# A change to a kernel

A Trainium2 kernel in raw Bass. Each change is traced through the code before it is run; then its result is given, and at the end why.

## The inputs

From the reference program:

~~~python
D_MODEL = 1024
BATCH = 1
SEQ = 128
DEPTH = 2
DEC_BATCH = 1
DEC_SEQ = 512
PAST_LEN = 128
GRID_W = 64
WIN_H = 8
WIN_W = 16
H_A = 8
HD_A = 64
A_WIDTH = H_A * HD_A
H_B = 4
HD_B = 128
B_WIDTH = H_B * HD_B
D_FF = 2816
N_MOD = 9
CHUNK = 128
Q_BLOCK = 128
ROPE_THETA = 10000.0
EPS = 1e-6
IN_COLS = 3 * A_WIDTH + 4 * B_WIDTH + 4 * H_B + 2 * D_MODEL
kernel_name = "hybrid_natten_mlstm_diffusion_step"
_drawn_inputs = setup_inputs
def setup_inputs(seed: int = 0) -> dict:
    key = jax.random.key(seed)
    ks = jax.random.split(key, 32)
    nrm = lambda k, shape, s=1.0: jax.random.normal(k, shape, jnp.float32) * s
    b_gates = jnp.concatenate([
        nrm(ks[24], (DEPTH, H_B), 0.1),
        3.0 + nrm(ks[25], (DEPTH, H_B), 0.5),
        nrm(ks[26], (DEPTH, H_B), 0.1),
        3.0 + nrm(ks[27], (DEPTH, H_B), 0.5)], axis=-1)
    return {
        "x_prompt": nrm(ks[0], (BATCH, SEQ, D_MODEL)),
        "x_sample": nrm(ks[1], (DEC_BATCH, DEC_SEQ, D_MODEL)),
        "cache_k": nrm(ks[2], (DEC_BATCH, DEPTH, PAST_LEN, H_A, HD_A)),
        "cache_v": nrm(ks[3], (DEC_BATCH, DEPTH, PAST_LEN, H_A, HD_A)),
        "state_C": nrm(ks[4], (DEC_BATCH, DEPTH, 2, H_B, HD_B, HD_B), 0.1),
        "state_n": nrm(ks[5], (DEC_BATCH, DEPTH, 2, H_B, HD_B), 0.3),
        "state_m": nrm(ks[6], (DEC_BATCH, DEPTH, 2, H_B), 0.5),
        "c": nrm(ks[7], (DEC_BATCH, D_MODEL)),
        "c_ctx": nrm(ks[8], (D_MODEL,)),
        "w_ada": nrm(ks[9], (DEPTH, D_MODEL, N_MOD * D_MODEL), D_MODEL ** -0.5),
        "b_ada": nrm(ks[10], (DEPTH, N_MOD * D_MODEL), 0.02),
        "g_norm": 1.0 + nrm(ks[11], (DEPTH, 3, D_MODEL), 0.05),
        "w_up1": nrm(ks[12], (DEPTH, D_MODEL, 2 * D_FF), D_MODEL ** -0.5),
        "w_dn1": nrm(ks[13], (DEPTH, D_FF, D_MODEL), D_FF ** -0.5),
        "w_in": nrm(ks[14], (DEPTH, D_MODEL, IN_COLS), D_MODEL ** -0.5),
        "b_gates": b_gates,
        "g_qn": 1.0 + nrm(ks[15], (DEPTH, HD_A), 0.05),
        "g_kn": 1.0 + nrm(ks[16], (DEPTH, HD_A), 0.05),
        "rpb": nrm(ks[17], (DEPTH, H_A, 2 * WIN_H - 1, 2 * WIN_W - 1), 0.1),
        "g_hn": 1.0 + nrm(ks[18], (DEPTH, B_WIDTH), 0.05),
        "w_pa": nrm(ks[19], (DEPTH, A_WIDTH, D_MODEL), A_WIDTH ** -0.5),
        "w_pb": nrm(ks[20], (DEPTH, B_WIDTH, D_MODEL), B_WIDTH ** -0.5),
        "w_o": nrm(ks[21], (DEPTH, D_MODEL, D_MODEL), D_MODEL ** -0.5),
        "w_up2": nrm(ks[22], (DEPTH, D_MODEL, 2 * D_FF), D_MODEL ** -0.5),
        "w_dn2": nrm(ks[23], (DEPTH, D_FF, D_MODEL), D_FF ** -0.5),
    }
def setup_inputs(seed=0):
    import zlib
    import numpy as np
    out = dict(_drawn_inputs(seed))
    spreads = {}
    factors = {'state_C': 4.77, 'state_n': 4.484, 'state_m': 8.0, 'g_qn': 8.0, 'rpb': 8.0, 'g_hn': 4.675}
    for name, (base, spread) in spreads.items():
        noise = np.random.default_rng([zlib.crc32(name.encode()), seed]).standard_normal(out[name].shape)
        drawn = base * np.exp(spread * noise) if base else spread * noise
        out[name] = __import__('jax').numpy.asarray(drawn.astype(out[name].dtype))
    for name, factor in factors.items():
        out[name] = (out[name] * factor).astype(out[name].dtype)
    return out
~~~

## The kernel

This version passes the check below. Parts that the changes do not touch are left out, as marked.

~~~python
from contextlib import ExitStack
import concourse.bass as bass
from concourse import mybir
F32 = mybir.dt.float32
F32R = mybir.dt.float32r
ACT = mybir.ActivationFunctionType
ALU = mybir.AluOpType
AX_X = mybir.AxisListType.X
P = 128
D_MODEL = 1024
KT = D_MODEL // P
DEPTH = 2
GRID_W = 64
NLAT = 512
NCTX = 128
NTOK = NLAT + NCTX
ROWS = NLAT // GRID_W
H_A, HD_A = 8, 64
H_B, HD_B = 4, 128
D_FF = 2816
N_MOD = 9
EPS = 1e-6
# ... lines 23 to 25 left out
CH = NTOK // P
LCH = NLAT // P
FF_PARTS = (8, 8, 6)
assert sum(FF_PARTS) * P == D_FF
VW = HD_B + 1
ROWP = 36
FROW = 64
QB_KEY = (0, 64, 192, 256)
QB_KIND = (0, 1, 1, 2)
WIN = 256
NUNIT = H_A * CH
C_ID, C_BO, C_ON, C_ROT, C_MASK, C_RESET = 0, 128, 256, 384, 512, 768
C_EPS = C_RESET + NTOK
C_ONE = C_EPS + 1
N_CONST = C_ONE + 1
P_GQK, P_GHN, P_BG, P_M0 = 0, 2, 6, 7
N_PAR = 8
ROW_STEPS, ROW_ABS, ROW_M = 18, 1, 8
NUM_FWD, NUM_BWD = 9, 10
NUM_STEPS = H_B * (NUM_FWD + NUM_BWD)
JOBS = N_MOD // 3
JOB_W = 3 * D_MODEL
JOB_PARTS = JOB_W // 1024
JOB_T = JOB_W // P
FFN_PAIRS = D_FF // P + 3 * KT // 2
INA_PAIRS, INB_PAIRS, OB_PAIRS, Y_PAIRS, O_PAIRS = 6, 6, 2, 2 * KT, KT // 2
MIX_PAIRS = INA_PAIRS + INB_PAIRS + OB_PAIRS + Y_PAIRS + O_PAIRS
PAIRS = 2 * FFN_PAIRS + MIX_PAIRS
SPLITS = (PAIRS + 1, PAIRS)
BUF = PAIRS // 2
X_UPD = 2 * 3 * KT + KT
X_IN = 16
H_TILES = 4 * KT
def build(nc, io):
    with ExitStack() as ctx:
        def sb(name, shape, dt=F32):
            return ctx.enter_context(nc.sbuf_tensor(name, shape, dt))
        def sem(name):
            return ctx.enter_context(nc.semaphore(name))
# ... lines 65 to 74 left out
        par = sb("par", [P, N_PAR])
        cond = sb("cond", [P, KT, 2])
        job_par = sb("job_par", [P, JOBS * DEPTH * (JOB_T + KT)])
        mod = sb("mod", [P, N_MOD * KT, 2])
        mod_a = sb("mod_a", [P, 3, KT, 2])
        gate = sb("gate", [P, 3, KT, 2])
        stat = sb("stat", [P, 3, NUNIT])
        small = sb("small", [P, 80])
        eps = const[:, C_EPS:C_EPS + 1]
        def area(at, *shape):
            n = 1
            for s in shape:
                n *= s
            a = pool[:, at:at + n]
            if len(shape) == 2:
                return a.rearrange("p (a b) -> p a b", b=shape[1])
            if len(shape) == 3:
                return a.rearrange("p (a b c) -> p a b c", b=shape[1], c=shape[2])
            return a
        hx, sq, rstd = area(0, 2, NTOK), area(2 * NTOK, 2, NTOK), area(4 * NTOK, NTOK)
        sg, gt, ssum = area(5 * NTOK, 2, NTOK), area(7 * NTOK, 2, NTOK), area(9 * NTOK, NTOK)
        ada_acc, ada_w = area(6400, 2, JOB_W), area(6400 + 2 * JOB_W, JOB_PARTS, 1024)
        qkv = area(0, 12, NTOK)
        att = area(8 * NTOK, CH, H_A * HD_A)
        v_tok = area(7680, 8, 512)
        cache_v, cache_k = area(11776, 512), area(12288, 4, P)
        bias = area(12800, 6, 384)
        s_neg, p_att, p_t = area(15104, 2, 384), area(15872, 2, 384), area(16640, 2, 384)
        qsq, qrs = area(15104, 2, NTOK), area(16384, 1024)
        wt, st, hnum = area(5120, NTOK), area(5760, NTOK), area(6400, CH, VW)
        c_out = area(7045, 2, VW)
        v_aug = area(7680, CH, H_B, VW)
        k_tok = area(10260, CH, 512)
        cos, sin = area(10260, NTOK), area(10900, NLAT)
        hb = area(12820, CH, 512)
        num, kw = area(15380, CH, VW), area(16025, CH, P)
        col = area(16665, 4, CH * ROWP)
        row_gate, row_m_rel = area(17408, NTOK), area(18048, NTOK)
        row_exp, row_lf, row_b, row_m = (area(12820 + i * NTOK, NTOK) for i in range(4))
        row_g, row_a, row_w = area(15380, NTOK), area(16020, NTOK), area(18688, NTOK)
        rtmp = area(12820, 2, NLAT)
        c_seq = [area(17408, LCH, VW), area(18688, LCH, VW)]
        hsq = area(10260, CH, 512)
        ob_sig, y = area(0, H_B, NTOK), area(2560, KT, NTOK)
        br_sig, ty = area(7680, 2, NTOK), area(8960, 2, NTOK)
        hbt = area(10260, 2, 512)
        ident, one = const[:, C_ID:C_ID + P], const[:, C_ONE:C_ONE + 1]
        head_ones, mean_ones = const[:, C_BO:C_BO + P], const[:, C_ON:C_ON + P]
# ... lines 123 to 128 left out
        bank = [ctx.enter_context(nc.psum_tensor(f"pair{b}", [P, 3, 512], F32)) for b in range(2)]
        m1 = ctx.enter_context(nc.psum_tensor("m1", [P, 512], F32))
        m2 = ctx.enter_context(nc.psum_tensor("m2", [P, 512], F32))
        pa, pb = bank
        def piece1(b):
            return bank[b][:, 0:2, 0:T1]
        def piece2(b):
            return bank[b][:, 2, :].rearrange("p (a b) -> p a b", b=T2)
        def by_column(ap):
            return ap.rearrange("p (c r) -> p r c", r=ROWS)
        def by_row(ap):
            return ap.rearrange("p (r c) -> p r c", c=GRID_W)
        const_in = sem("const_in")
        par_in = sem("par_in")
        x_upd = sem("x_upd")
        landed = [sem("landed0"), sem("landed1")]
        raw_free = [sem("raw_free0"), sem("raw_free1")]
        hi_ready = [sem("hi_ready0"), sem("hi_ready1")]
        lo_ready = [sem("lo_ready0"), sem("lo_ready1")]
        strip_done = [sem("strip_done0"), sem("strip_done1")]
        taken = [sem("taken0"), sem("taken1")]
        cond_ready = sem("cond_ready")
        ada_in = [sem(f"ada_in{j}") for j in range(JOB_PARTS)]
        ada_step = sem("ada_step")
        acc_zeroed, ada_summed, mods = sem("acc_zeroed"), sem("ada_summed"), sem("mods")
        sq_ready, ssum_step, ms_done = sem("sq_ready"), sem("ssum_step"), sem("ms_done")
        ln_done, rstd_ready = sem("ln_done"), sem("rstd_ready")
        h_scaled, h_hi_ready, h_lo_ready = (sem(s) for s in ("h_scaled", "h_hi_ready", "h_lo_ready"))
        cache_in = sem("cache_in")
        silu_done, g_hi_ready, g_lo_ready = (sem(s) for s in ("silu_done", "g_hi_ready", "g_lo_ready"))
        gate_taken = sem("gate_taken")
        qsq_ready, qss_done, qln_done, qrs_ready, qk_normed = (sem(s) for s in ("qsq_ready", "qss_done", "qln_done", "qrs_ready", "qk_normed"))
        vt_done, vt_taken = sem("vt_done"), sem("vt_taken")
        bias_in = [sem("bias_in0"), sem("bias_in1")]
        s_done, s_taken, p_ready, pt_done, pt_taken = (sem(s) for s in ("s_done", "s_taken", "p_ready", "pt_done", "pt_taken"))
        pv_done, rinv_ready, att_ready = sem("pv_done"), sem("rinv_ready"), sem("att_ready")
        at_done, at_hi, at_lo = sem("at_done"), sem("at_hi"), sem("at_lo")
        kv_out, rope_in = sem("kv_out"), sem("rope_in")
        gq = sem("gq")
        rot_done, rope_step = sem("rot_done"), sem("rope_step")
        kt_done, kt_taken, va_done, va_taken, ones_set = (sem(s) for s in ("kt_done", "kt_taken", "va_done", "va_taken", "ones_set"))
        row_step, row_act = sem("row_step"), sem("row_act")
# ... lines 171 to 181 left out
        INA = FFN_PAIRS
        INB = INA + INA_PAIRS
        OB = INB + INB_PAIRS
        YS = OB + OB_PAIRS
        OS = YS + Y_PAIRS
        F2 = OS + O_PAIRS
        def fills(l, pair):
            return l * BUF + pair // 2 + 1
        def filled(l, pair):
            return l * PAIRS + pair + 2
        def ada_steps(l, j):
            return l * (JOBS * KT) + (j + 1) * KT
        def row_of(n):
            return 32 * (n % 2) + n // 2
        def steps_before(l, n):
            return l * NUM_STEPS + (n // 2) * (NUM_FWD + NUM_BWD) + (n % 2) * NUM_FWD
        def at_views(dst, c):
            src = pa[:, c % 2, :]
            if c == LCH:
                return src.rearrange("p (f t) -> p f t", f=4), dst[:, 0:4, NLAT:NTOK]
            w = GRID_W // LCH
            return (src.rearrange("p (f c r) -> p f c r", f=4, r=ROWS),
                    dst[:, 0:4, 0:NLAT].rearrange("p f (r c) -> p f c r", r=ROWS)[:, :, c * w:(c + 1) * w, :])
        settled = sem("settled")
        def settle(eng):
            eng.sem_inc(settled, 1)
        block = ctx.enter_context(nc.Block())
        @block.sync
        def _(sp):
            for s in range(2):
                sp.sem_inc(raw_free[s], 1)
            def load(s, l, use, src):
                sp.wait_ge(raw_free[s], l * SPLITS[s] + use + 1)
                sp.dma_start(w_raw[:, s, 0:src.shape[-1]], src).then_inc(landed[s], 16)
            def stream(l, pairs, use, src):
                with sp.Fori(0, pairs) as i:
                    for s in range(2):
                        load(s, l, use[s] + i, src[l, bass.ds(i * 2 + s, 1), :, :].rearrange("a p n -> p (a n)"))
            def ada(n, at):
                for j in range(JOB_PARTS):
                    sp.wait_ge(ada_step, n * JOB_PARTS + (j + 1))
                    sp.dma_start(ada_w[:, j:j + 1, :], io["w_ada"][bass.ds(at, 1), :, j * 1024:(j + 1) * 1024]
                                 .rearrange("a p n -> p a n")).then_inc(ada_in[j], 16)
            def ffn(l, use, up, dn, dn_last, jobs):
                for f, n in enumerate(FF_PARTS):
                    first = sum(FF_PARTS[:f])
                    part, before = up[:, 2 * first:2 * (first + n)], [u + first + 4 * f for u in use]
                    if f < len(jobs):
                        with sp.Fori(0, KT) as i:
                            for s in range(2):
                                load(s, l, before[s] + i, part[l, bass.ds(i * 2 + s, 1), :, :]
                                     .rearrange("a p n -> p (a n)"))
                            ada(i + ada_steps(l, jobs[f]), i + (l * (JOBS * KT) + jobs[f] * KT))
                    else:
                        stream(l, n, before, part)
                    src = dn[:, f * KT:(f + 1) * KT] if f < 2 else dn_last
                    stream(l, KT // 2, [u + first + n + 4 * f for u in use], src)
            with sp.Fori(0, KT) as i:
                ada(i, i + (DEPTH * JOBS - 1) * KT)
            with sp.Fori(0, DEPTH) as l:
                ffn(l, (0, 0), io["up1"], io["dn1a"], io["dn1b"], (0, 1))
                stream(l, INA_PAIRS, (INA, INA), io["w_in"][:, 0:12])
                load(0, l, INB, io["wg"][bass.ds(l, 1)].rearrange("a p n -> p (a n)"))
                for s in range(2):
                    load(s, l, INB + 1 - s, io["w_in"][bass.ds(l, 1), 12 + s].rearrange("a p n -> p (a n)"))
                sp.wait_ge(h_lo_ready, l * H_TILES + KT + 1)
                sp.wait_ge(mods, l * (3 * JOBS) + 9)
                for h in range(H_A):
                    if h >= 2:
                        sp.wait_ge(s_taken, l * NUNIT + (h - 1) * CH)
                    sp.dma_start(bias[:, 3 * (h % 2):3 * (h % 2) + 3, :],
                                 io["bias"][bass.ds(l, 1), h].rearrange("a p k n -> p (a k) n")
                                 ).then_inc(bias_in[h % 2], 16)
                with sp.Fori(1, INB_PAIRS) as i:
                    for s in range(2):
                        load(s, l, INB + 1 - s + i,
                             io["w_in"][l, bass.ds(i * 2 + 12 + s, 1), :, :].rearrange("a p n -> p (a n)"))
                stream(l, OB_PAIRS, (OB + 1, OB), io["w_in"][:, 24:28])
                with sp.Fori(0, KT) as d:
                    for s in range(2):
                        load(s, l, d * 2 + (YS + 1 - s),
# ... lines 263 to 266 left out
                stream(l, O_PAIRS, (OS + 1, OS), io["w_o"])
                sp.wait_ge(ht_lo, (l + 1) * CH)
                settle(sp)
                ffn(l, (F2 + 1, F2), io["up2"], io["dn2a"], io["dn2b"], (2,))
            sp.wait_ge(x_upd, X_IN + DEPTH * X_UPD)
            sp.dma_start(io["y"], x[:]).then_inc(out_done, 16)
            sp.wait_ge(out_done, 16)
            sp.wait_ge(kv_out, DEPTH * 32)
            sp.wait_ge(cout_out, DEPTH * 8 * 16)
            sp.wait_ge(m_out, DEPTH * 32)
        @block.gpsimd
        def _(po):
            def split_lo(s, l, n):
                po.wait_ge(hi_ready[s], l * SPLITS[s] + n + 1)
                nc.gpsimd.tensor_tensor(w_lo[:, s, :], w_raw[:, s, :], w_hi[:, s, :].bitcast(F32),
                                        ALU.subtract).then_inc(lo_ready[s], 1)
                po.wait_ge(lo_ready[s], l * SPLITS[s] + n + 1)
                po.sem_inc(raw_free[s], 1)
            with po.Fori(0, DEPTH) as l:
                with po.Fori(0, INB) as i:
                    for s in range(2):
                        split_lo(s, l, i)
                split_lo(0, l, INB)
                po.wait_ge(qk_normed, (l + 1) * 8)
                settle(po)
                po.dma_start(io["new_k"][bass.ds(l, 1)].rearrange("a p f t -> p (a f) t"),
                             qkv[:, 4:8, NLAT:NTOK]).then_inc(kv_out, 16)
                po.wait_ge(taken[1], fills(l, INB - 1) + 1)
                settle(po)
                po.dma_start(io["new_v"][bass.ds(l, 1)].rearrange("a p f t -> p (a f) t"),
                             qkv[:, 8:12, NLAT:NTOK]).then_inc(kv_out, 16)
                for s in range(2):
                    split_lo(s, l, INB + 1 - s)
                po.wait_ge(at_done, (l + 1) * CH)
                settle(po)
                po.dma_start(pool[:, 10260:10260 + NTOK + NLAT], io["rope"]).then_inc(rope_in, 16)
                with po.Fori(1, INB_PAIRS) as i:
                    for s in range(2):
                        split_lo(s, l, i + INB + 1 - s)
                for s in range(2):
                    split_lo(s, l, OB + 1 - s)
                po.wait_ge(row_step, l * ROW_STEPS + ROW_M)
                settle(po)
                po.dma_start(io["new_m"][bass.ds(l, 1), 0].rearrange("a h o -> (a h) o"),
                             row_m[0:H_B, NTOK - 1:NTOK]).then_inc(m_out, 16)
                po.dma_start(io["new_m"][bass.ds(l, 1), 1].rearrange("a h o -> (a h) o"),
                             row_m[32:32 + H_B, NLAT:NLAT + 1]).then_inc(m_out, 16)
                for n in range(2 * H_B):
                    if n < 2:
                        po.wait_ge(cols_done, (l + 1) * 2)
                        po.wait_ge(row_step, (l + 1) * ROW_STEPS)
                    else:
                        po.wait_ge(inter_done, l * 8 + n - 1)
                    settle(po)
                    po.dma_start(c_seq[n % 2][:, 0:1, :], io["state_c"][bass.ds(l, 1), :, n, :]
                                 .rearrange("a p n -> p a n")).then_inc(c_in[n % 2], 16)
                    if n >= 1:
                        po.wait_ge(cout_ready, l * 8 + n)
                        settle(po)
                        po.dma_start(io["new_c"][bass.ds(l, 1), :, n - 1, :].rearrange("a p n -> p a n"),
                                     c_out[:, (n - 1) % 2:(n - 1) % 2 + 1, :]).then_inc(cout_out, 16)
                po.wait_ge(cout_ready, l * 8 + 8)
                settle(po)
                po.dma_start(io["new_c"][bass.ds(l, 1), :, 7, :].rearrange("a p n -> p a n"),
                             c_out[:, 1:2, :]).then_inc(cout_out, 16)
                with po.Fori(1, PAIRS - OB) as i:
                    for s in range(2):
                        split_lo(s, l, i + OB + 1 - s)
        @block.scalar
        def _(ac):
            ac.dma_start(const[:], io["const"]).then_inc(const_in, 16)
            ac.dma_start(cond[:], io["cond"]).then_inc(const_in, 16)
            ac.dma_start(job_par[:], io["job_par"]).then_inc(const_in, 16)
            ac.dma_start(x[:], io["x"]).then_inc(x_upd, X_IN)
# ... lines 341 to 343 left out
            ac.wait_ge(const_in, 48)
            nc.scalar.activation(cond[:], cond[:], ACT.Silu).then_inc(cond_ready, 1)
            def split_hi(s, l, n):
                ac.wait_ge(strip_done[s], l * SPLITS[s] + n + 1)
                ac.wait_ge(landed[s], (l * SPLITS[s] + n) * 16 + 16)
                nc.scalar.activation(w_hi[:, s, :], w_raw[:, s, :], ACT.Copy).then_inc(hi_ready[s], 1)
            def squares(n, done, pair):
                for k in (2 * pair, 2 * pair + 1):
                    if done is not None:
                        ac.wait_ge(x_upd, done + (k + 1))
                    if k >= 3:
                        ac.wait_ge(ssum_step, n * (KT - 1) + (k - 2))
                    nc.scalar.activation(sq[:, k % 2, :] if k else ssum, x[:, k, :], ACT.Square).then_inc(sq_ready, 1)
            def norm(l, i):
                n = l * 3 + i
                ac.wait_ge(ms_done, n + 1)
                nc.scalar.activation(rstd[:, 0:T1], m1[:, 0:T1], ACT.Ln, bias=eps).then_inc(ln_done, 1)
                nc.scalar.activation(rstd[:, T1:NTOK], m2[:, 0:T2], ACT.Ln, bias=eps).then_inc(ln_done, 1)
                ac.wait_ge(ln_done, n * 2 + 2)
                nc.scalar.activation(rstd, rstd, ACT.Exp, scale=-0.5).then_inc(rstd_ready, 1)
                for k in range(KT):
                    ac.wait_ge(h_scaled, n * KT + (k + 1))
                    for g, cols in ((0, slice(0, NLAT)), (1, slice(NLAT, NTOK))):
                        ins = nc.scalar.activation(h_hi[:, k, cols], hx[:, k % 2, cols], ACT.Identity,
                                                   bias=mod[:, 3 * i * KT + k, g:g + 1])
                    ins.then_inc(h_hi_ready, 1)
            def last_pairs(l, at, n, done, next_splits=True):
                for i in range(KT // 2):
                    if i < KT // 2 - 1 or next_splits:
                        for s in range(2):
                            split_hi(s, l, at[s] + i)
                    squares(n, done, i)
            def ffn(l, base, split, j, last):
                for f, n in enumerate(FF_PARTS):
                    first = sum(FF_PARTS[:f])
                    at = base + first + 4 * f
                    with ac.Fori(0, n // 2) as q:
                        for b in range(2):
                            for s in range(2):
                                split_hi(s, l, q * 2 + (at + b + 1 + (split if s == 0 else 0)))
                            ac.wait_ge(strip_done[1], q * 2 + filled(l, at + b))
                            nc.scalar.activation(sg[:, b, 0:T1], bank[b][:, 0, 0:T1], ACT.Silu)
                            nc.scalar.activation(sg[:, b, T1:NTOK], bank[b][:, 2, 0:T2], ACT.Silu)\
                                .then_inc(silu_done, 1)
                            ac.wait_ge(taken[b], q + (fills(l, at + b) + 1))
                            nc.scalar.activation(g_hi[:, bass.ds(q * 2 + b, 1), :],
                                                 gt[:, b:b + 1, :], ACT.Copy).then_inc(g_hi_ready, 1)
                    at += n
                    if f < 2:
                        with ac.Fori(0, KT // 2) as i:
                            for s in range(2):
                                split_hi(s, l, i + (at + 1 + (split if s == 0 else 0)))
                    else:
                        last_pairs(l, (at + 1 + split, at + 1), l * 3 + 1 + 2 * j,
                                   l * X_UPD + X_IN + (2, 6)[j] * KT, not last)
            def q_rs(l, t):
                nc.scalar.activation(qrs[:, 0:NLAT], m1[:], ACT.Ln, bias=eps).then_inc(qln_done, 1)
                nc.scalar.activation(qrs[:, NLAT:NTOK], m2[:, 0:NCTX], ACT.Ln, bias=eps).then_inc(qln_done, 1)
                ac.wait_ge(qln_done, (l * 8 + t) * 2 + 2)
                nc.scalar.activation(qrs[:, 0:NTOK], qrs[:, 0:NTOK], ACT.Exp, scale=-0.5).then_inc(qrs_ready, 1)
# ... lines 404 to 406 left out
            with ac.Fori(0, DEPTH) as l:
# ... lines 408 to 413 left out
                norm(l, 1)
                ac.wait_ge(mods, l * (3 * JOBS) + 9)
                ac.dma_start(cache_v, io["cache_v"][bass.ds(l, 1)].rearrange("a p n -> p (a n)")).then_inc(cache_in, 16)
                ac.dma_start(cache_k, io["cache_k"][bass.ds(l, 1)].rearrange("a p f n -> p (a f) n")).then_inc(cache_in, 16)
# ... lines 418 to 472 left out
                ac.wait_ge(cols_done, l * 2 + 2)
                nc.scalar.activation(col[:, 0, :], m1[:, 0:180], ACT.Copy).then_inc(cols_ready, 1)
                nc.scalar.activation(col[:, 1, :], m1[:, 180:360], ACT.Exp).then_inc(cols_ready, 1)
                nc.scalar.activation(small[:, 8:48], m1[:, 360:400], ACT.Exp).then_inc(cols_ready, 1)
                nc.scalar.activation(col[:, 2, :], m2[:, 0:180], ACT.Exp).then_inc(cols_ready, 1)
                nc.scalar.activation(col[:, 3, :], m2[:, 180:360], ACT.Exp, scale=-1.0).then_inc(cols_ready, 1)
# ... lines 479 to 520 left out
        def _(pe):
            def passes(s, k, t, out1, out2, xh, xl, begin, end, shared=False):
                w = slice(k * P, (k + 1) * P)
                for j, (a, b) in enumerate(((w_hi, xh), (w_hi, xl), (w_lo, xh))):
                    first, last = begin and j == 0, end and j == 2
                    nc.tensor.matmul(out1, a[:, s, w], b[:, t, 0:T1], start=first, stop=last)
                    mm = nc.tensor.matmul(out2, a[:, s, w], b[:, t, T1:NTOK], start=first and not (shared and s == 1),
                                          stop=last and not (shared and s == 0))
                return mm
            def strip(s, l, n, out1, out2, xh, xl, tiles):
                pe.wait_ge(lo_ready[s], l * SPLITS[s] + n + 1)
                for k, t in enumerate(tiles):
                    mm = passes(s, k, t, out1, out2, xh, xl, k == 0, k == len(tiles) - 1)
                mm.then_inc(strip_done[s], 1)
# ... lines 535 to 551 left out
            def pairs(l, at, count, xh, xl, tiles, ready=None, extra=0):
                settle(pe)
                if ready is not None:
                    for b in range(2):
                        pair(l, at + b, b, xh, xl, tiles, None if b else ready, extra)
                with pe.Fori(0 if ready is None else 1, count // 2) as q:
                    for b in range(2):
                        pair(l, at + b, b, xh, xl, tiles, None, extra, q)
            def norm(l, i):
                n = l * 3 + i
                pe.wait_ge(ssum_step, n * (KT - 1) + (KT - 1))
                nc.tensor.matmul(m1[:, 0:T1], mean_ones, ssum[:, 0:T1], start=True, stop=True)
                nc.tensor.matmul(m2[:, 0:T2], mean_ones, ssum[:, T1:NTOK], start=True, stop=True).then_inc(ms_done, 1)
            def modulation(job):
                pe.wait_ge(ada_step, job * (KT * JOB_PARTS) + (KT * JOB_PARTS + JOB_PARTS))
                settle(pe)
                for t in range(JOB_T):
                    for g in range(2):
                        mm = nc.tensor.matmul(m1[:, 2 * t + g:2 * t + g + 1], ada_acc[:, g, t * P:(t + 1) * P], one,
                                              start=True, stop=True)
                mm.then_inc(ada_summed, 1)
            def ffn(l, base, extra, j, jobs):
                for f, n in enumerate(FF_PARTS):
                    at = base + sum(FF_PARTS[:f]) + 4 * f
                    pairs(l, at, n, h_hi, h_lo, range(KT), None if f else l * H_TILES + (0, 3 * KT)[j], extra)
                    pe.wait_ge(g_lo_ready, (l * 2 + j) * (D_FF // P) + sum(FF_PARTS[:f + 1]) + 2)
                    pairs(l, at + n, KT // 2, g_hi, g_lo, range(n), None, extra)
                    if f < len(jobs):
                        if f:
                            pe.wait_ge(mods, l * (3 * JOBS) + 3 * jobs[f] + 3)
                        modulation(l * JOBS + (jobs[f] + 1))
            pe.wait_ge(const_in, 48)
            pe.wait_ge(cond_ready, 1)
            for k in range(KT):
                for j in range(JOB_PARTS):
                    pe.wait_ge(ada_in[j], k * 16 + 16)
                    for t in range(JOB_T // JOB_PARTS):
                        at, edge = j * (JOB_T // JOB_PARTS) + t, (k, j, t)
                        mm = nc.tensor.matmul(m1[:, 2 * at:2 * at + 2], ada_w[:, j, t * P:(t + 1) * P], cond[:, k, :],
                                              start=edge == (0, 0, 0), stop=edge == (KT - 1, JOB_PARTS - 1, JOB_T // JOB_PARTS - 1))
                    mm.then_inc(ada_step, 1)
            pe.sem_inc(ada_summed, 1)
            with pe.Fori(0, DEPTH) as l:
                pe.wait_ge(mods, l * (3 * JOBS) + 3)
                norm(l, 0)
                ffn(l, F1, 0, 0, (0, 1))
                pe.wait_ge(mods, l * (3 * JOBS) + 9)
                norm(l, 1)
                pairs(l, INA, INA_PAIRS, h_hi, h_lo, range(KT), l * H_TILES + KT)
                strip(0, l, INB, m1[:, 0:T1], m2[:, 0:T2], h_hi, h_lo, range(KT))
                pe.wait_ge(gate_taken, l * 2 + 2)
                for t in range(8):
                    n = l * 8 + t
                    pe.wait_ge(qsq_ready, n + 1)
                    if t >= 1:
                        pe.wait_ge(qln_done, n * 2)
                    nc.tensor.matmul(m1[:], head_ones, qsq[:, t % 2, 0:NLAT], start=True, stop=True)
                    nc.tensor.matmul(m2[:, 0:NCTX], head_ones, qsq[:, t % 2, NLAT:NTOK], start=True, stop=True)\
                        .then_inc(qss_done, 1)
                pe.wait_ge(taken[0], fills(l, INB - 2) + 1)
                pe.wait_ge(taken[1], fills(l, INB - 1) + 1)
                for i in range(8):
# ... lines 614 to 616 left out
                    for f in range(4):
                        mm = nc.tensor.transpose((pa if i % 2 == 0 else pb)[:, 2, f * P:(f + 1) * P],
                                                 qkv[:, 8 + f, t0:t0 + P], ident)
                    mm.then_inc(vt_done, 1)
                pe.wait_ge(qk_normed, l * 8 + 8)
                pe.wait_ge(cache_in, l * 32 + 32)
                def scores(u):
                    h, qb = u // CH, u % CH
                    n, hp = l * NUNIT + u, slice(64 * (h % 2), 64 * (h % 2) + 64)
                    if u >= 2:
                        pe.wait_ge(s_taken, n - 1)
                    out = pa[:, u % 2, :]
                    q = qkv[hp, h // 2, qb * P:(qb + 1) * P]
                    if qb < LCH:
                        nc.tensor.matmul(out[:, 0:WIN], q, qkv[hp, 4 + h // 2, QB_KEY[qb]:QB_KEY[qb] + WIN],
                                         start=True, stop=True)
                    k = cache_k[hp, h // 2, :] if qb < LCH else qkv[hp, 4 + h // 2, NLAT:NTOK]
                    nc.tensor.matmul(out[:, WIN:384], q, k, start=True, stop=True).then_inc(s_done, 1)
                def parts(u):
                    return range(3) if u % CH < LCH else range(2, 3)
                def turn(u):
                    n = l * NUNIT + u
                    pe.wait_ge(p_ready, n + 1)
                    if u == 0:
                        pe.wait_ge(vt_taken, l * 8 + 8)
                    if u >= 2:
                        pe.wait_ge(pt_taken, n - 1)
                    out = (pa[:, 2, :], pb[:, 0, :])[u % 2]
                    for j in parts(u):
                        mm = nc.tensor.transpose(out[:, j * P:(j + 1) * P], p_att[:, u % 2, j * P:(j + 1) * P], ident)
                    mm.then_inc(pt_done, 1)
                def weighted(u):
# ... lines 649 to 718 left out
                for n in range(2 * H_B):
# ... lines 720 to 725 left out
                    if n % 2 == 0:
                        for c in range(CH):
                            cc = slice(c * P, (c + 1) * P)
                            out = pa[:, 0, cc] if c < LCH else pa[:, 1, 0:P]
                            mm = nc.tensor.matmul(out, qkv[:, 4 + h, cc], qkv[:, h, cc], start=True, stop=True)
                        mm.then_inc(kq_done, 1)
                    pick = ident[rows, row_of(n):row_of(n) + 1].broadcast_to([ROWP, P])
                    nc.tensor.matmul(pa[:, 2, :], pick, row_m_rel[rows, 0:NLAT], start=True, stop=True)
                    nc.tensor.matmul(pb[:, 0, 0:P], pick, row_m_rel[rows, NLAT:NTOK], start=True, stop=True)\
                        .then_inc(mb_done, 1)
                    pe.wait_ge(kw_ready, g + 1)
                    for j, c in enumerate(order[0:3]):
                        nc.tensor.matmul(m1[:, j * VW:(j + 1) * VW], kw[:, c, :], v_aug[:, c, h, :], start=True, stop=True)
                    nc.tensor.matmul(pb[:, 2, 2 * VW:3 * VW], kw[:, LCH, :], v_aug[:, LCH, h, :], start=True, stop=True)\
                        .then_inc(upd_done, 1)
                    pe.wait_ge(c_in[n % 2], (l * 4 + n // 2) * 16 + 16)
                    pe.wait_ge(mb_taken, g * 2 + 2)
                    c0 = order[0]
                    nc.tensor.matmul(pb[:, 0, P:P + VW], qkv[:, h, c0 * P:(c0 + 1) * P], c_seq[n % 2][:, 0, :],
                                     start=True, stop=True)
                    pe.wait_ge(st_ready, g * 2 + 2)
                    for c in range(CH):
                        out = pb[:, 1, c * VW:(c + 1) * VW] if c < 3 else pb[:, 2, (c - 3) * VW:(c - 2) * VW]
                        mm = nc.tensor.matmul(out, st[:, c * P:(c + 1) * P], v_aug[:, c, h, :], start=True, stop=True)
                    mm.then_inc(intra_done, 1)
                    for j in range(1, LCH):
                        c = order[j]
                        pe.wait_ge(c_step, g * 3 + j)
                        mm = nc.tensor.matmul(m2[:, (c - rest) * VW:(c - rest + 1) * VW], qkv[:, h, c * P:(c + 1) * P],
                                              c_seq[n % 2][:, j, :], start=True, stop=True)
                    mm.then_inc(inter_done, 1)
# ... lines 757 to 760 left out
                pe.wait_ge(hb_step, l * 3 + 3)
                for c in range(CH):
                    if c >= 2:
                        pe.wait_ge(ht_prod, l * CH + c - 1)
                    for f in range(H_B):
                        mm = nc.tensor.transpose((m1, m2)[c % 2][:, f * P:(f + 1) * P], hb[:, c, f * P:(f + 1) * P], ident)
                    mm.then_inc(ht_done, 1)
                with pe.Fori(0, KT) as d:
                    pair(l, YS, 0, h_hi, h_lo, range(KT), None, 1, d)
                    pe.wait_ge(ht_lo, l * CH + CH)
                    pair(l, YS + 1, 1, g_hi, g_lo, range(4), None, 1, d, tiles1=range(4, 8))
                pairs(l, OS, O_PAIRS, h_hi, h_lo, range(KT), l * H_TILES + 2 * KT, 1)
                norm(l, 2)
                ffn(l, F2, 1, 1, (2,))
        @block.vector
        def _(dv):
            dv.sem_inc(g_lo_ready, 2)
            dv.sem_inc(ty_step, 1)
            dv.sem_inc(ada_step, JOB_PARTS)
            dv.wait_ge(const_in, 48)
            def norm(l, i):
                n, m = (l * 3 + i) * KT, l * H_TILES + (0, KT, 3 * KT)[i]
                both = ((0, slice(0, NLAT)), (1, slice(NLAT, NTOK)))
                dv.wait_ge(rstd_ready, l * 3 + i + 1)
                def low(k):
                    dv.wait_ge(h_hi_ready, m + k + 1)
                    for g, cols in both:
                        ins = nc.vector.scalar_tensor_tensor(h_lo[:, k, cols], hx[:, k % 2, cols],
                                                             mod[:, 3 * i * KT + k, g:g + 1],
                                                             h_hi[:, k, cols].bitcast(F32), ALU.add, ALU.subtract)
                    ins.then_inc(h_lo_ready, 1)
                for k in range(KT):
                    if k >= 2:
                        dv.wait_ge(h_lo_ready, m + k - 1)
                    for g, cols in both:
                        ins = nc.vector.scalar_tensor_tensor(hx[:, k % 2, cols], x[:, k, cols], mod_a[:, i, k, g:g + 1],
                                                             rstd[:, cols], ALU.mult, ALU.mult)
                    ins.then_inc(h_scaled, 1)
                    if k >= 1:
                        low(k - 1)
                low(KT - 1)
            def sum_squares(n, pair):
                for k in (2 * pair, 2 * pair + 1):
                    if k == 0:
                        continue
                    dv.wait_ge(sq_ready, n * KT + (k + 1))
                    if k >= 2:
                        dv.wait_ge(ssum_step, n * (KT - 1) + (k - 1))
                    nc.vector.tensor_tensor(ssum, ssum, sq[:, k % 2, :], ALU.add).then_inc(ssum_step, 1)
            def zero_acc(job):
                nc.vector.memset(ada_acc, 0.0).then_inc(acc_zeroed, 1)
                dv.wait_ge(acc_zeroed, job)
            def ada(n, k):
                for j in range(JOB_PARTS):
                    dv.wait_ge(ada_in[j], n * 16 + 16)
                    dv.wait_ge(ada_step, n * JOB_PARTS + (j + 1))
                    for g in range(2):
                        cols = slice(j * 1024, (j + 1) * 1024)
                        ins = nc.vector.scalar_tensor_tensor(ada_acc[:, g:g + 1, cols], ada_w[:, j:j + 1, :],
                                                             cond[:, bass.ds(k, 1), g:g + 1].rearrange("p a b -> p (a b)"),
                                                             ada_acc[:, g:g + 1, cols], ALU.mult, ALU.add)
                    ins.then_inc(ada_step, 1)
            def modulation(job, i, at):
                dv.wait_ge(ada_summed, job + 1)
                nc.vector.tensor_tensor(mod[:, i * JOB_T:(i + 1) * JOB_T, :],
                                        m1[:, 0:2 * JOB_T].rearrange("p (j g) -> p j g", g=2),
                                        job_par[:, bass.ds(at, JOB_T), None].broadcast_to([P, JOB_T, 2]),
                                        ALU.add).then_inc(mods, 1)
                dv.wait_ge(mods, job * 3 + 1)
                nc.vector.scalar_tensor_tensor(
                    mod_a[:, i], mod[:, (3 * i + 1) * KT:(3 * i + 2) * KT, :], 1.0,
                    job_par[:, bass.ds(at + JOB_T, KT), None].broadcast_to([P, KT, 2]), ALU.add, ALU.mult).then_inc(mods, 1)
                nc.vector.tensor_scalar(gate[:, i], mod[:, (3 * i + 2) * KT:(3 * i + 3) * KT, :],
                                        1.0 if i == 1 else 0.5, None, ALU.mult).then_inc(mods, 1)
                dv.wait_ge(mods, job * 3 + 3)
            def add_to_x(l, at, done, which, q=0):
# ... lines 837 to 839 left out
                for s in range(2):
                    t = done_tile(q, b, s)
                    end = s * T2 + NLAT - T1
                    for g, cols, ps in ((0, slice(0, T1), bank[b][:, s:s + 1, 0:T1]),
                                        (0, slice(T1, NLAT), bank[b][:, 2:3, s * T2:end]),
                                        (1, slice(NLAT, NTOK), bank[b][:, 2:3, end:(s + 1) * T2])):
                        ins = nc.vector.scalar_tensor_tensor(x[:, t, cols], ps, gate_at(which, t, g), x[:, t, cols],
                                                             ALU.mult, ALU.add)
                    ins.then_inc(x_upd, 1)
                dv.wait_ge(x_upd, done + 2)
                dv.sem_inc(taken[b], 1)
            def done_tile(q, b, s):
                return bass.ds(q * 4 + (2 * b + s), 1)
            def gate_at(which, t, g):
                return gate[:, which, t, g]
            def add_pairs(l, at, done, which, n=None):
                if n is not None:
                    for p in range(KT // 2):
                        if p >= 1:
                            sum_squares(n, p - 1)
                        add_to_x(l, at + p % 2, done + 2 * p, which, p // 2)
                    sum_squares(n, KT // 2 - 1)
                    return
                settle(dv)
                with dv.Fori(0, KT // 4) as q:
                    for b in range(2):
                        add_to_x(l, at + b, q * 4 + (done + 2 * b), which, q)
            def ffn(l, base, j, jobs):
                step = JOB_T + KT
                for f, n in enumerate(FF_PARTS):
                    first = sum(FF_PARTS[:f])
                    at = base + first + 4 * f
                    if f < len(jobs):
                        zero_acc(l * JOBS + (jobs[f] + 1))
                    settle(dv)
                    with dv.Fori(0, n // 2) as q:
                        for b in range(2):
                            if f < len(jobs):
                                ada(q * 2 + (b + ada_steps(l, jobs[f])), q * 2 + b)
                            done = q * 2 + (l * 2 + j) * (D_FF // P) + (first + b)
                            dv.wait_ge(silu_done, done + 1)
                            dv.wait_ge(g_lo_ready, done + 1)
                            nc.vector.tensor_tensor(gt[:, b, 0:T1], sg[:, b, 0:T1], bank[b][:, 1, 0:T1], ALU.mult)
                            nc.vector.tensor_tensor(gt[:, b, T1:NTOK], sg[:, b, T1:NTOK], bank[b][:, 2, T2:2 * T2],
                                                    ALU.mult).then_inc(taken[b], 1)
                            dv.wait_ge(g_hi_ready, done + 1)
                            nc.vector.tensor_tensor(g_lo[:, bass.ds(q * 2 + b, 1), :], gt[:, b:b + 1, :],
                                                    g_hi[:, bass.ds(q * 2 + b, 1), :].bitcast(F32), ALU.subtract)\
                                .then_inc(g_lo_ready, 1)
                    add_pairs(l, at + n, l * X_UPD + (X_IN + (0, 4 * KT)[j] + f * KT), 2 * j,
                              l * 3 + 1 + 2 * j if f == 2 else None)
                    if f < len(jobs):
                        job = jobs[f]
                        modulation(l * JOBS + (job + 1), (job + 1) % JOBS, l * (JOBS * step) + job * step)
            dv.wait_ge(cond_ready, 1)
            dv.wait_ge(ada_step, JOB_PARTS * (KT + 1))
            modulation(0, 0, (DEPTH * JOBS - 1) * (JOB_T + KT))
            for p in range(KT // 2):
                sum_squares(0, p)
            with dv.Fori(0, DEPTH) as l:
                norm(l, 0)
                ffn(l, F1, 0, (0, 1))
                norm(l, 1)
                dv.wait_ge(par_in, l * 16 + 16)
                with dv.Fori(0, INA_PAIRS // 2) as q:
                    for b in range(2):
                        dv.wait_ge(strip_done[1], q * 2 + filled(l, INA + b))
                        for s in range(2):
                            dst = by_column(qkv[:, bass.ds(q * 4 + (2 * b + s), 1), 0:NLAT].rearrange("p a n -> p (a n)"))
                            end = s * T2 + NLAT - T1
                            nc.vector.tensor_copy(dst[:, 0:R1, :], by_row(bank[b][:, s, 0:T1]))
                            nc.vector.tensor_copy(dst[:, R1:ROWS, :], by_row(bank[b][:, 2, s * T2:end]))
                        nc.vector.tensor_copy(qkv[:, bass.ds(q * 4 + 2 * b, 2), NLAT:NTOK],
                                              piece2(b)[:, :, NLAT - T1:T2]).then_inc(taken[b], 1)
                gr = slice(0, FROW + ROWP)
                dv.wait_ge(strip_done[0], l * SPLITS[0] + INB + 2)
                nc.vector.tensor_scalar(row_gate[gr, 0:T1], m1[gr, 0:T1], par[gr, P_BG:P_BG + 1], None, ALU.add)\
                    .then_inc(gate_taken, 1)
                nc.vector.tensor_scalar(row_gate[gr, T1:NTOK], m2[gr, 0:T2], par[gr, P_BG:P_BG + 1], None, ALU.add)\
                    .then_inc(gate_taken, 1)
                nc.vector.tensor_scalar(small[:, 73:74], par[:, P_GQK:P_GQK + 1], HD_A ** -0.5, None, ALU.mult)\
                    .then_inc(gq, 1)
                dv.wait_ge(gq, l + 1)
# ... lines 923 to 927 left out
                for u in range(NUNIT + 2):
                    n = l * NUNIT + u
                    if u < NUNIT:
# ... lines 931 to 936 left out
                        lo, kind = (0, QB_KIND[qb]) if qb < LCH else (WIN, 0)
                        settle(dv)
                        nc.vector.tensor_tensor_reduce(s_neg[:, u % 2, lo:384], pa[:, u % 2, lo:384],
                                                       bias[:, 3 * (h % 2) + kind, lo:384], -1.0, 3.0e38,
# ... lines 941 to 953 left out
                for c in range(CH):
                    dv.wait_ge(at_hi, l * CH + c + 1)
                    src, dst = at_views(g_lo, c)
                    nc.vector.tensor_tensor(dst, src, at_views(g_hi, c)[1].bitcast(F32), ALU.subtract).then_inc(at_lo, 1)
                with dv.Fori(0, INB_PAIRS // 2) as q:
                    for b in range(2):
                        dv.wait_ge(strip_done[1], q * 2 + filled(l, INB + b))
# ... lines 961 to 980 left out
                def step(ins):
                    ins.then_inc(row_step, 1)
                    at[0] = at[0] + 1
                    dv.wait_ge(row_step, at[0])
# ... lines 985 to 1011 left out
                def chunks(ap):
                    return ap.rearrange("p (c t) -> p c t", t=P)
# ... lines 1014 to 1021 left out
                for n in range(2 * H_B):
# ... lines 1023 to 1038 left out
                    for j in range(3):
                        if j >= 1:
                            dv.wait_ge(c_step, g * 3 + j)
                        v.scalar_tensor_tensor(c_seq[n % 2][:, j + 1, :], c_seq[n % 2][:, j, :], dec[:, n, order[j]:order[j] + 1],
                                               m1[:, j * VW:(j + 1) * VW], ALU.mult, ALU.add).then_inc(c_step, 1)
                    dv.wait_ge(wt_ready, (g + 1) * CH)
                    dv.wait_ge(kq_done, l * 4 + h + 1)
# ... lines 1046 to 1095 left out
                def h_low(c):
                    dv.wait_ge(ht_hi, l * CH + c + 1)
                    v.tensor_tensor(g_lo[:, 4:8, c * P:(c + 1) * P], hbt[:, c % 2, :].rearrange("p (f t) -> p f t", f=4),
                                    g_hi[:, 4:8, c * P:(c + 1) * P].bitcast(F32), ALU.subtract).then_inc(ht_lo, 1)
# ... lines 1100 to 1126 left out
def kernel(x_prompt, x_sample, cache_k, cache_v, state_C, state_n, state_m, c, c_ctx,
# ... lines 1128 to 1132 left out
    A = np.asarray
    f32 = np.float32
    def strips(w):
        w = A(w)
        l, k, n = w.shape
        return w.reshape(l, k // P, P, n // P, P).transpose(0, 3, 2, 1, 4).reshape(l, n // P, P, k)
    def columns(v, tiles):
        v = A(v)
        return v.reshape(v.shape[0], -1, tiles, P).transpose(0, 3, 1, 2).reshape(v.shape[0], P, -1)
    def interleave(a, b):
        return np.stack([a, b], axis=2).reshape(a.shape[0], -1, *a.shape[2:])
    def up(w):
        s = strips(w)
        return interleave(s[:, :D_FF // P], s[:, D_FF // P:])
    def down(w):
        w, out, r = A(w), [], 0
        for n in FF_PARTS:
            out.append(strips(w[:, r:r + n * P]))
            r += n * P
        return np.concatenate(out[:2], axis=1), out[2]
# ... lines 1153 to 1158 left out
    for to, j in gate_at:
        wg[:, :, to:to + H_B] = win[:, :, aw + bw + j * H_B:aw + bw + (j + 1) * H_B]
    par = np.zeros((DEPTH, P, N_PAR), f32)
    par[:, :, P_GQK] = np.tile(A(g_qn), (1, 2))
    par[:, :, P_GQK + 1] = np.tile(A(g_kn), (1, 2))
    par[:, :, P_GHN:P_BG] = columns(g_hn, H_B)
    for to, j in gate_at:
# ... lines 1166 to 1171 left out
    ada = A(w_ada).reshape(DEPTH, KT, P, JOBS, JOB_W).transpose(0, 3, 1, 2, 4).reshape(DEPTH * JOBS, KT, P, JOB_W)
    ada = np.roll(ada, -1, axis=0).reshape(-1, P, JOB_W)
# ... lines 1174 to 1194 left out
    rope[:, :NLAT] = np.tile(np.cos(ang).T, (2, 1))
    rope[:, NLAT:NTOK] = 1.0
    rope[:, NTOK:] = np.tile(np.sin(ang).T, (2, 1))
# ... lines 1198 to 1219 left out
        "w_ada": ada, "job_par": job_par, "up1": up(w_up1), "dn1a": ff1, "dn1b": ff1b, "wg": strips(wg)[:, 0],
# ... lines 1221 to 1226 left out
    io, feed = {}, {}
    for name, a in arrays.items():
        a = np.ascontiguousarray(a)
        feed[f"in_{name}"] = a
        io[name] = nc.dram_tensor(f"in_{name}", a.shape, F32, kind="ExternalInput").ap()
    for name, shape in outs.items():
        io[name] = nc.dram_tensor(f"out_{name}", shape, F32, kind="ExternalOutput").ap()
# ... lines 1234 to 1236 left out
    def cache(a):
        return a.transpose(0, 3, 2, 1).reshape(1, DEPTH, NCTX, H_A, HD_A)
# ... lines 1239 to 1244 left out
~~~

## The check

Each version is built for the chip and then run in the instruction-level simulator with its race detector on. The run must end, and the outputs must be finite and agree with the reference within bounds. A version can fail by a data race, a semaphore race, a deadlock, NaN or inf, wrong values, a read of memory that it has not written, or a refusal by the build. The simulator fills memory that was never written with NaN and refuses most reads of bytes that still belong to an earlier tile.

## Change 1, to the kernel above

~~~diff
--- before.py
+++ after.py
@@ -94,6 +94,7 @@
         hx, sq, rstd = area(0, 2, NTOK), area(2 * NTOK, 2, NTOK), area(4 * NTOK, NTOK)
         sg, gt, ssum = area(5 * NTOK, 2, NTOK), area(7 * NTOK, 2, NTOK), area(9 * NTOK, NTOK)
         ada_acc, ada_w = area(6400, 2, JOB_W), area(6400 + 2 * JOB_W, JOB_PARTS, 1024)
+        ada_w0 = area(6400, 3, JOB_W)
         qkv = area(0, 12, NTOK)
         att = area(8 * NTOK, CH, H_A * HD_A)
         v_tok = area(7680, 8, 512)
@@ -148,7 +149,9 @@
         strip_done = [sem("strip_done0"), sem("strip_done1")]
         taken = [sem("taken0"), sem("taken1")]
         cond_ready = sem("cond_ready")
+        first_in = [sem(f"first_in{j}") for j in range(3 * JOB_PARTS)]
         ada_in = [sem(f"ada_in{j}") for j in range(JOB_PARTS)]
+        first_used = sem("first_used")
         ada_step = sem("ada_step")
         acc_zeroed, ada_summed, mods = sem("acc_zeroed"), sem("ada_summed"), sem("mods")
         sq_ready, ssum_step, ms_done = sem("sq_ready"), sem("ssum_step"), sem("ms_done")
@@ -236,8 +239,13 @@
                         stream(l, n, before, part)
                     src = dn[:, f * KT:(f + 1) * KT] if f < 2 else dn_last
                     stream(l, KT // 2, [u + first + n + 4 * f for u in use], src)
-            with sp.Fori(0, KT) as i:
-                ada(i, i + (DEPTH * JOBS - 1) * KT)
+            for k in range(KT):
+                for j in range(JOB_PARTS):
+                    if k >= 3:
+                        sp.wait_ge(first_used, (k - 3) * JOB_PARTS + (j + 1))
+                    cols = slice(j * 1024, (j + 1) * 1024)
+                    sp.dma_start(ada_w0[:, k % 3, cols], io["w_ada"][(DEPTH * JOBS - 1) * KT + k, :, cols]
+                                 ).then_inc(first_in[k % 3 * JOB_PARTS + j], 16)
             with sp.Fori(0, DEPTH) as l:
                 ffn(l, (0, 0), io["up1"], io["dn1a"], io["dn1b"], (0, 1))
                 stream(l, INA_PAIRS, (INA, INA), io["w_in"][:, 0:12])
@@ -584,12 +592,12 @@
             pe.wait_ge(cond_ready, 1)
             for k in range(KT):
                 for j in range(JOB_PARTS):
-                    pe.wait_ge(ada_in[j], k * 16 + 16)
+                    pe.wait_ge(first_in[k % 3 * JOB_PARTS + j], k // 3 * 16 + 16)
                     for t in range(JOB_T // JOB_PARTS):
                         at, edge = j * (JOB_T // JOB_PARTS) + t, (k, j, t)
-                        mm = nc.tensor.matmul(m1[:, 2 * at:2 * at + 2], ada_w[:, j, t * P:(t + 1) * P], cond[:, k, :],
+                        mm = nc.tensor.matmul(m1[:, 2 * at:2 * at + 2], ada_w0[:, k % 3, at * P:(at + 1) * P], cond[:, k, :],
                                               start=edge == (0, 0, 0), stop=edge == (KT - 1, JOB_PARTS - 1, JOB_T // JOB_PARTS - 1))
-                    mm.then_inc(ada_step, 1)
+                    mm.then_inc(first_used, 1)
             pe.sem_inc(ada_summed, 1)
             with pe.Fori(0, DEPTH) as l:
                 pe.wait_ge(mods, l * (3 * JOBS) + 3)
@@ -776,7 +784,6 @@
         def _(dv):
             dv.sem_inc(g_lo_ready, 2)
             dv.sem_inc(ty_step, 1)
-            dv.sem_inc(ada_step, JOB_PARTS)
             dv.wait_ge(const_in, 48)
             def norm(l, i):
                 n, m = (l * 3 + i) * KT, l * H_TILES + (0, KT, 3 * KT)[i]
@@ -812,7 +819,7 @@
                 dv.wait_ge(acc_zeroed, job)
             def ada(n, k):
                 for j in range(JOB_PARTS):
-                    dv.wait_ge(ada_in[j], n * 16 + 16)
+                    dv.wait_ge(ada_in[j], n * 16 + (16 - 16 * KT))
                     dv.wait_ge(ada_step, n * JOB_PARTS + (j + 1))
                     for g in range(2):
                         cols = slice(j * 1024, (j + 1) * 1024)
@@ -892,7 +899,8 @@
                         job = jobs[f]
                         modulation(l * JOBS + (job + 1), (job + 1) % JOBS, l * (JOBS * step) + job * step)
             dv.wait_ge(cond_ready, 1)
-            dv.wait_ge(ada_step, JOB_PARTS * (KT + 1))
+            dv.wait_ge(first_used, JOB_PARTS * KT)
+            dv.sem_inc(ada_step, JOB_PARTS * (KT + 1))
             modulation(0, 0, (DEPTH * JOBS - 1) * (JOB_T + KT))
             for p in range(KT // 2):
                 sum_squares(0, p)
@@ -901,6 +909,7 @@
                 ffn(l, F1, 0, (0, 1))
                 norm(l, 1)
                 dv.wait_ge(par_in, l * 16 + 16)
+                settle(dv)
                 with dv.Fori(0, INA_PAIRS // 2) as q:
                     for b in range(2):
                         dv.wait_ge(strip_done[1], q * 2 + filled(l, INA + b))
~~~

### Trace

1. The diff, hunk by hunk.
 - `ada_w0 = area(6400, 3, JOB_W)` adds a view of `pool`, columns 6400 to 15616.
 - New semaphores: nine `first_in` and one `first_used`.
 - sync: the `Fori` of `ada(i, ...)` becomes 24 static DMAs into `ada_w0[:, k % 3, cols]`, gated by `first_used`, signalling `first_in[k % 3 * JOB_PARTS + j]`.
 - tensor: the opening matmuls read `ada_w0`, wait on `first_in` and increment `first_used`, no longer `ada_step`.
 - vector: the early `sem_inc(ada_step, JOB_PARTS)` goes; the `ada_in` wait drops by `16 * KT`; a wait on `first_used` and `sem_inc(ada_step, JOB_PARTS * (KT + 1))` come before `modulation(0, ...)`; `settle(dv)` is added before the INA loop.

2. Bounds and overlaps. JOB_W = 3072, so slots 0, 1, 2 start at 6400, 9472, 12544 and the last ends at 15616. `ada_w` also ends at 6400 + 6144 + 3072 = 15616, so no new pool column is reached. What else is live in `pool` during the opening job? The squares write `sq` (1280 to 2560) and `ssum` (5760 to 6400), ending exactly where `ada_w0` starts. `sg`, `gt` and `hx` lie below 6400 too. No overlap and no growth of SBUF.

3. Shapes and source. The destination `ada_w0[:, k % 3, cols]` is [128, 1024]. The source index is 5 * 8 + k = 40 to 47 in an array reshaped to (48, 128, 3072), and `[40 + k, :, cols]` is [128, 1024]. The old `at` was `i + (DEPTH * JOBS - 1) * KT`, the same tiles. Dtype is F32 on both sides, and partitions are the leading dimension of the SBUF side. Legal for a DMA issued from SP.

4. Matmul operand. Old: `ada_w[:, j, t * P:(t + 1) * P]`, which is job column j * 1024 + t * 128. New: `at * P` with at = 8j + t, giving the same column. For k = 7, j = 2, t = 7: at = 23, columns 2944 to 3072 of slot 1. Output columns and start/stop edges are unchanged, so accumulation in `m1` is as before.

5. Fill of the slots, first trips. k = 0, 1, 2 issue nine DMAs without waiting, one semaphore each. PE at k = 0, j = 0 waits `first_in[0] >= 16`; that is the full increment of one DMA, which the Trainium skill (DMA page) says is the point at which all the data has landed. No two in-flight DMAs share a semaphore here.

6. Middle trip, k = 3, j = 1. SP waits `first_used >= 0 * 3 + 2 = 2`. PE increments once per (k, j) in order, so 2 means the matmuls of k = 0, j = 1 completed; each increment hangs on the last matmul of its group and matmuls complete in program order. The overwrite of slot 0 part 1 follows that read. Could the wait of 32 on `first_in[1]` mix two DMAs? The k = 3 DMA is issued only after PE has met 16 there, so the first has already landed. Closed for both data and semaphore.

7. Last trip, k = 7, j = 2. SP waits `first_used >= 4 * 3 + 3 = 15`, which is k = 4, j = 2, the previous user of slot 1. PE waits `first_in[1 * 3 + 2] >= 2 * 16 + 16 = 48`: users of slot 1 are k = 1, 4, 7, three DMAs, 48. Slot 2 has k = 2, 5 and peaks at 32. All counts reachable. PE itself first needs `const_in` and `cond_ready`, which ACT supplies without SP, so no cycle forms.

8. Handoff to DV. `dv.wait_ge(first_used, 24)` is met by exactly 8 * 3 increments. PE's `sem_inc(ada_summed, 1)` runs on the sequencer and may fire before the matmuls finish. Does `modulation(0, ...)` then read `m1` too early? `first_used >= 24` sits before it and comes from the last matmul itself. Closed by that wait.

9. `ada_step` totals. Before: 3 from DV plus 24 from PE = 27. Now: one increment of 3 * 9 = 27. SP's first loop load has n = `ada_steps(0, 0)` = 8 and waits 25, 26, 27 for j = 0, 1, 2: all met by that increment. n = 9, j = 0 waits 28, needing DV's n = 8, j = 0 step. PE's `modulation(1)` waits 24 + 27 = 51, and one job adds 24 to 27. Only DV now increments this semaphore, so no rival increments can meet a wait.

10. Reuse of the memory after the opening. SP's n = 8 loads write 12544 to 15616, which is slot 2, last read by PE at k = 5. Is that ordered? SP's wait of 25 needs DV's `sem_inc`, which follows `first_used >= 24`. Likewise `zero_acc` clears 6400 to 12544 (slots 0 and 1, including the k = 6, 7 DMAs) after the same DV wait. Those DMAs had landed, because PE waited on each before its matmuls. Ordered.

11. `ada_in` counts. The opening no longer feeds it, so n = 8 must expect 16. The new wait gives 8 * 16 + (16 - 128) = 16; n = 9 gives 32. For l = 1, job 2, last n = 32 + 16 + 7 = 55: 880 - 112 = 768 = 48 loads * 16. Loads run over n = 8 to 55, which is 48. Is the negative constant a trouble? The smallest value is 16, so the wait never asks for a negative number. PE's other `ada_in` wait was in the opening block and is replaced.

12. `settle(dv)` before the INA loop increments `settled`, which no printed line waits on. It follows `wait_ge(par_in, ...)` and changes no ordering others rely on. Two more increments over the run are harmless.

13. Semaphore space. About 68 are in printed lines and some are left out (lines 171 to 181); ten more should fit under the 256 on the core, of which some are reserved, unless the unseen lines hold many. The omitted lines might also name `ada_step` or `ada_in`; after the opening `ada_step` keeps its old values, so such a wait would only matter for `ada_in`, whose only printed waiters are adjusted.

14. Weighing. No fault was found. The riskiest new access is SP's overwrite of `ada_w0` slots and the later reuse of slot 2 by `ada_w`; the first is closed by `sp.wait_ge(first_used, (k - 3) * JOB_PARTS + (j + 1))`, the second by `dv.wait_ge(first_used, JOB_PARTS * KT)` before the increment of `ada_step`. The forecast is a pass, with a small remainder for unseen lines.

Verdict before the run: it passes the check (chance of passing: 91 in 100).

### Result

The version passed the check.

## Why change 1 passed

A near version failed with a semaphore race:

~~~text
SemaphoreRace: PE (I-3427) waits for semaphore $116 ada_in0 >= 16, which can be met by SP (I-54) (incremented it to 16) and also by SP (I-60) (incremented it to 48): on hardware the wait may pass after either.
~~~

From that version to this one (the hunks that bear on the fault; 2 others are left out):

~~~diff
--- before.py
+++ after.py
@@ -150,5 +150,7 @@
         taken = [sem("taken0"), sem("taken1")]
         cond_ready = sem("cond_ready")
+        first_in = [sem(f"first_in{j}") for j in range(3 * JOB_PARTS)]
         ada_in = [sem(f"ada_in{j}") for j in range(JOB_PARTS)]
+        first_used = sem("first_used")
         ada_step = sem("ada_step")
         acc_zeroed, ada_summed, mods = sem("acc_zeroed"), sem("ada_summed"), sem("mods")
@@ -241,8 +243,8 @@
                 for j in range(JOB_PARTS):
                     if k >= 3:
-                        sp.wait_ge(ada_step, (k - 2) * JOB_PARTS + (j + 1))
+                        sp.wait_ge(first_used, (k - 3) * JOB_PARTS + (j + 1))
                     cols = slice(j * 1024, (j + 1) * 1024)
                     sp.dma_start(ada_w0[:, k % 3, cols], io["w_ada"][(DEPTH * JOBS - 1) * KT + k, :, cols]
-                                 ).then_inc(ada_in[j], 16)
+                                 ).then_inc(first_in[k % 3 * JOB_PARTS + j], 16)
             with sp.Fori(0, DEPTH) as l:
                 ffn(l, (0, 0), io["up1"], io["dn1a"], io["dn1b"], (0, 1))
@@ -591,10 +593,10 @@
             for k in range(KT):
                 for j in range(JOB_PARTS):
-                    pe.wait_ge(ada_in[j], k * 16 + 16)
+                    pe.wait_ge(first_in[k % 3 * JOB_PARTS + j], k // 3 * 16 + 16)
                     for t in range(JOB_T // JOB_PARTS):
                         at, edge = j * (JOB_T // JOB_PARTS) + t, (k, j, t)
                         mm = nc.tensor.matmul(m1[:, 2 * at:2 * at + 2], ada_w0[:, k % 3, at * P:(at + 1) * P], cond[:, k, :],
                                               start=edge == (0, 0, 0), stop=edge == (KT - 1, JOB_PARTS - 1, JOB_T // JOB_PARTS - 1))
-                    mm.then_inc(ada_step, 1)
+                    mm.then_inc(first_used, 1)
             pe.sem_inc(ada_summed, 1)
             with pe.Fori(0, DEPTH) as l:
@@ -819,5 +820,5 @@
             def ada(n, k):
                 for j in range(JOB_PARTS):
-                    dv.wait_ge(ada_in[j], n * 16 + 16)
+                    dv.wait_ge(ada_in[j], n * 16 + (16 - 16 * KT))
                     dv.wait_ge(ada_step, n * JOB_PARTS + (j + 1))
                     for g in range(2):
~~~

The change puts up to three DMAs of one part j in flight, since k = 0, 1, 2 issue with no wait. The easiest break is therefore PE's wait for one of them.

The DMA page of the Trainium skill gives the rule: a DMA's +16 arrives in pieces from engines that finish independently. When DMAs in flight share a semaphore, the earlier threshold can be met before the earlier data has landed.

The near version used `ada_in[j]` for all. PE's wait for `ada_in0 >= 16` could be met by SP (I-54) or by SP (I-60), which brought it to 48. These are likely the DMAs of k = 0 and k = 2 at j = 0.

The passing version signals `first_in[k % 3 * JOB_PARTS + j]`, and PE waits for `k // 3 * 16 + 16` there. A slot's semaphore is reused only after `sp.wait_ge(first_used, (k - 3) * JOB_PARTS + (j + 1))`. PE increments `first_used` after it has met the slot's previous threshold, so each semaphore has one DMA in flight.

Since `ada_in` no longer counts the opening loads, DV's threshold drops by 16 * KT = 128, giving 16 at n = 8. The later `ada` loads stay one deep per part. Both are code facts. A chip run of either version: not run.

The trace in hindsight. The forecast was right. Steps 5 and 6 decided it: one semaphore per slot and part, and the k = 3 DMA issued only after PE met 16 on the same semaphore. Step 7's 48 for slot 1 (k = 1, 4, 7), step 9's 27 and 51, and step 11's 768 from 48 loads all recount correctly. Step 13 rested on left-out lines, both for the semaphore total and for other waiters on `ada_in`; the pass settles that the build accepts the total and that no unseen wait fails in the simulator.

To carry over. When a change deepens DMA prefetch from one buffer to several, check that each slot in flight that is waited for on its own has its own completion semaphore, and that the slot's next DMA is issued only after the waiter has met the previous threshold or, as far as the semaphore goes, after the increments which that wait counted. Then recount every later wait on a semaphore that no longer receives those increments.
